# A change to a kernel

A Trainium2 kernel in raw Bass. Each change is traced through the code before it is run; then its result is given, and at the end why.

## The inputs

From the reference program:

~~~python
D_MODEL = 1024
BATCH = 1
SEQ = 256
DEPTH = 2
HEAD_DIM = 64
CHUNK = 64
Q_BLOCK = 128
N_HEADS_A = 8
N_HEADS_B = 8
N_HEADS_C = 8
N_HEADS_D = 8
N_KV_D = 2
LEFT_CHUNKS_C = 8
REL_CLIP = 128
WINDOW_D = 128
WINDOW_CHUNKS_D = WINDOW_D // CHUNK
D_FF = 2816
D_PLE = 256
EPS = 1e-6
NEG = -1e30
A_W = N_HEADS_A * HEAD_DIM
B_W = N_HEADS_B * HEAD_DIM
C_W = N_HEADS_C * HEAD_DIM
D_W = N_HEADS_D * HEAD_DIM
KV_W = N_KV_D * HEAD_DIM
MIX_EVEN = A_W + B_W
MIX_ODD = C_W + D_W
IN_EVEN = 3 * A_W + N_HEADS_A + 3 * B_W
IN_ODD = 3 * C_W + D_W + 2 * KV_W
kernel_name = 'hybrid_streaming_fox_sb_chunk_swa'
_drawn_inputs = setup_inputs
def setup_inputs(seed: int = 0) -> dict:
    key = jax.random.key(seed)
    ks = jax.random.split(key, 24)
    f32 = jnp.float32
    ne = (DEPTH + 1) // 2
    no = DEPTH // 2
    def w(k, shape, fan_in):
        return jax.random.normal(k, shape, f32) * fan_in ** -0.5
    def gain(k, shape):
        return 1.0 + 0.01 * jax.random.normal(k, shape, f32)
    return {
        'x': jax.random.normal(ks[0], (BATCH, SEQ, D_MODEL), f32),
        'p': jax.random.normal(ks[1], (DEPTH, BATCH, SEQ, D_PLE), f32),
        'ln_ffn1': gain(ks[2], (DEPTH, D_MODEL)),
        'w_ffn1_gu': w(ks[3], (DEPTH, D_MODEL, 2 * D_FF), D_MODEL),
        'w_ffn1_down': w(ks[4], (DEPTH, D_FF, D_MODEL), D_FF),
        'ln_mix': gain(ks[5], (DEPTH, D_MODEL)),
        'w_in_even': w(ks[6], (ne, D_MODEL, IN_EVEN), D_MODEL),
        'b_forget': 1.0 + 5.0 * jax.random.uniform(ks[7], (ne, N_HEADS_A), f32),
        'w_out_even': w(ks[8], (ne, MIX_EVEN, D_MODEL), MIX_EVEN),
        'w_in_odd': w(ks[9], (no, D_MODEL, IN_ODD), D_MODEL),
        'rel_bias': 0.1 * jax.random.normal(ks[10], (no, N_HEADS_C, 2 * REL_CLIP + 1), f32),
        'sinks': 0.5 * jax.random.normal(ks[11], (no, N_HEADS_D), f32),
        'w_out_odd': w(ks[12], (no, MIX_ODD, D_MODEL), MIX_ODD),
        'ln_ffn2': gain(ks[13], (DEPTH, D_MODEL)),
        'w_ffn2_gu': w(ks[14], (DEPTH, D_MODEL, 2 * D_FF), D_MODEL),
        'w_ffn2_down': w(ks[15], (DEPTH, D_FF, D_MODEL), D_FF),
        'ln_ple': gain(ks[16], (DEPTH, D_MODEL)),
        'w_ple_gate': w(ks[17], (DEPTH, D_MODEL, D_MODEL), D_MODEL),
        'w_ple_proj': w(ks[18], (DEPTH, D_PLE, D_MODEL), D_PLE),
        'ln_final': gain(ks[19], (D_MODEL,)),
    }
def setup_inputs(seed=0):
    import zlib
    import numpy as np
    out = dict(_drawn_inputs(seed))
    spreads = {}
    factors = {'ln_ffn1': 8.0,
     'ln_mix': 8.0,
     'rel_bias': 31.774,
     'sinks': 7.806,
     'ln_ffn2': 8.0,
     'ln_ple': 64.0,
     'ln_final': 32.215}
    for name, (base, spread) in spreads.items():
        noise = np.random.default_rng([zlib.crc32(name.encode()), seed]).standard_normal(out[name].shape)
        drawn = base * np.exp(spread * noise) if base else spread * noise
        out[name] = __import__('jax').numpy.asarray(drawn.astype(out[name].dtype))
    for name, factor in factors.items():
        out[name] = (out[name] * factor).astype(out[name].dtype)
    return out
~~~

## The kernel

This version passes the check below. Parts that the changes do not touch are left out, as marked.

~~~python
from contextlib import ExitStack
import concourse.bass as bass
from concourse import mybir
ALU = mybir.AluOpType
ACT = mybir.ActivationFunctionType
AX_X = mybir.AxisListType.X
F32 = mybir.dt.float32
F32R = mybir.dt.float32r
BF16 = mybir.dt.bfloat16
I32 = mybir.dt.int32
P = 128
D_MODEL, SEQ, D_FF, D_PLE, DEPTH = 1024, 256, 2816, 256, 2
HD = 64
HEADS = 8
GROUP_W = HEADS * HD
# ... lines 16 to 20 left out
TOK = SEQ // P
# ... lines 22 to 25 left out
W_FORGET = 256 + HEADS
SLOT = KD * W_FORGET
CH_DOWN = (KF // 2) * P
LOGITS = 3 * P
# ... lines 30 to 34 left out
        self.kind, self.layer, self.which, self.c0, self.chunks = kind, layer, which, c0, chunks
# ... lines 36 to 40 left out
    for layer in range(DEPTH):
# ... lines 42 to 53 left out
def in_tiles(layer):
    tiles = []
    chunk = 0
    for group in range(2):
        neg = not (layer == 0 and group == 1)
        scale = -SCALE if neg else SCALE
        if layer == 1 and group == 1:
            tiles.append((chunk, 0, "k", 4, 1.0))
            for t in range(TOK):
# ... lines 63 to 81 left out
PROJ_ROWS = [(t, half) for t in range(TOK) for half in range(2)]
GATE_ROWS = [(t, r) for t in range(TOK) for r in range(4)]
# ... lines 84 to 89 left out
def chunk_ends(phases):
    ends, T = [], 0
    for ph in phases:
# ... lines 93 to 102 left out
        elif ph.kind == "proj":
            ends.append(T + (len(PROJ_ROWS) if ph.layer == DEPTH - 1 else PLE_TILES.index(("p", KD - 1)) + 1))
        elif ph.kind == "gate" and ph.layer == DEPTH - 1:
            T += len(PROJ_ROWS) + len(GATE_ROWS)
            ends += [T] * ph.chunks
        elif ph.kind == "gate":
            ends += [T + PLE_TILES.index(("g", 2 * r + 1)) + 1 for r in range(ph.chunks)]
            T += len(PLE_TILES)
        else:
            ends += [T + 2 * r + 2 for r in range(ph.chunks)]
            T += 2 * ph.chunks
    return ends
def trunk(nc, x, p, ln_ffn1, w_ffn1_gu, w_ffn1_down, ln_mix, w_in_even, b_forget, w_out_even, w_in_odd,
          rel_bias, sinks, w_out_odd, ln_ffn2, w_ffn2_gu, w_ffn2_down, ln_ple, w_ple_gate, w_ple_proj,
          ln_final, out):
    phases, n_chunks = plan()
    n_ffn = 0
    for ph in phases:
        if ph.kind == "gu":
            ph.F0 = KF * n_ffn
            n_ffn += 1
        elif ph.kind == "down":
            ph.F0 = KF * (n_ffn - 1)
    tile_end = chunk_ends(phases)
    rel_scratch = nc.dram_tensor("rel_scratch", [HEADS, 3 * P], F32)
    with ExitStack() as ctx:
        def sb(name, shape, dt):
            return ctx.enter_context(nc.sbuf_tensor(name, shape, dt))
        def sem(name):
            return ctx.enter_context(nc.semaphore(name))
        xT = sb("xT", [P, KD, SEQ], F32)
        xsA = sb("xsA", [P, KD, 2, SEQ], F32R)
        raw = sb("raw", [P, RING, SLOT], F32)
        wsp = sb("wsp", [P, RING, 2, SLOT], F32R)
        with ExitStack() as region:
            osp = region.enter_context(nc.sbuf_tensor("osp", [P, KD, 2, SEQ], F32R))
            qT = region.enter_context(nc.sbuf_tensor("qT", [P, 8, SEQ], F32))
            kT = region.enter_context(nc.sbuf_tensor("kT", [P, 8, SEQ], F32))
            vN = region.enter_context(nc.sbuf_tensor("vN", [P, TOK, 2 * GROUP_W], F32))
        with ExitStack() as region:
            hankel = region.enter_context(nc.sbuf_tensor("hankel", [P, HEADS, 257], F32))
        with ExitStack() as region:
            xin = region.enter_context(nc.sbuf_tensor("xin", [P, TOK, D_MODEL], F32))
            gin = region.enter_context(nc.sbuf_tensor("gin", [P, P], F32))
            proj = region.enter_context(nc.sbuf_tensor("proj", [P, KD, SEQ], F32))
            yT = region.enter_context(nc.sbuf_tensor("yT", [P, KD, SEQ], F32))
            yN = region.enter_context(nc.sbuf_tensor("yN", [P, TOK, D_MODEL], F32))
# ... lines 150 to 155 stand in the diff
            gain_rows = region.enter_context(nc.sbuf_tensor("gain_rows", [P, D_MODEL], F32))
            region.enter_context(nc.sbuf_tensor("pin_pad", [P, 6 * 2 * SEQ - TOK * D_PLE - D_MODEL], F32))
            psp = region.enter_context(nc.sbuf_tensor("psp", [P, KPLE, 2, SEQ], F32R))
        bias = sb("bias", [P, HEADS, LOGITS], F32)
        probs = sb("probs", [P, 2, LOGITS + 2], F32)
        probsT = sb("probsT", [P, 4, LOGITS], F32)
        swa_scale = sb("swa_scale", [P, HEADS // 2], F32)
        mask_causal = sb("mask_causal", [P, LOGITS], F32)
        dist_swa = sb("dist_swa", [P, LOGITS], F32)
        mask_sb = sb("mask_sb", [P, P], BF16)
        identb = sb("identb", [P, P], BF16)
        ident = sb("ident", [P, P], F32)
        cumtri = sb("cumtri", [P, 2 * P], F32)
        negtri = sb("negtri", [P, P], F32)
        negones = sb("negones", [P, P], F32)
        gains = sb("gains", [P, (4 * DEPTH + 1) * KD], F32)
        gate_n = sb("gate_n", [P, 2, SEQ], F32)
        silu = sb("silu", [P, SEQ], F32)
        hidden = sb("hidden", [P, SEQ], F32)
        tile_s = sb("tile_s", [P, SEQ], F32)
        sq = sb("sq", [P, 2, SEQ], F32)
        cross = sq
        sqsum = sb("sqsum", [P, SEQ], F32)
        ssum = sb("ssum", [P, 2], F32)
        rstd = sb("rstd", [P, SEQ], F32)
        rdiag = sb("rdiag", [P, TOK, P], F32)
        var = sb("var", [P, 2], F32)
        nhalf = sb("nhalf", [P, 2], F32)
        rcol = sb("rcol", [P, 2], F32)
        rtmp = sb("rtmp", [P, 2], F32)
        row_sq = sb("row_sq", [P, len(GATE_ROWS)], F32)
        rfin = sb("rfin", [P, TOK], F32)
        bf = sb("bf", [P, HEADS], F32)
        nsink = sb("nsink", [P, HEADS], F32)
        fl = sb("fl", [P, TOK, HEADS], F32)
        fa = sb("fa", [P, TOK, HEADS], F32)
        logf = sb("logf", [P, TOK, HEADS], F32)
        fcum = sb("fcum", [P, TOK, HEADS], F32)
        negmax = sb("negmax", [P, 2, 2], F32)
        rowsum = sb("rowsum", [P, 4, 2], F32)
        rinv = sb("rinv", [P, 4, 2], F32)
        ps = ctx.enter_context(nc.psum_tensor("ps", [P, 8, 512], F32))
        BANK_S, BANK_PT, BANK_F = 4, 6, 7
        BANK_O = (3, 7)
        BANK_COL, BANK_ROW = 7, 6
        BANK_D = 4
        landed = [sem(f"landed{s}") for s in range(RING)]
        hi = sem("hi")
        lo = sem("lo")
        tile_done = sem("tile_done")
        in_g, in_p, in_small = sem("in_g"), sem("in_p"), sem("in_small")
        in_x = [sem(f"in_x{b}") for b in range(2)]
        in_g0, in_w0, x_turned, sq_nat = sem("in_g0"), sem("in_w0"), sem("x_turned"), sem("sq_nat")
        quarter_hi, quarter_lo = sem("quarter_hi"), sem("quarter_lo")
        in_rel, rel_out, rel_back, rel_ext = sem("in_rel"), sem("rel_out"), sem("rel_back"), sem("rel_ext")
        consts = sem("consts")
        dist_abs, dist_done = sem("dist_abs"), sem("dist_done")
        gains_t, gains_ready = sem("gains_t"), sem("gains_ready")
        gu_cross, gu_sum, gu_norm = sem("gu_cross"), sem("gu_sum"), sem("gu_norm")
        gu_silu, gu_prod, gu_hi, gu_lo = sem("gu_silu"), sem("gu_prod"), sem("gu_hi"), sem("gu_lo")
        resid, xs_hi, xs_lo = sem("resid"), sem("xs_hi"), sem("xs_lo")
        sq_ready, sq_added = sem("sq_ready"), sem("sq_added")
        col_done, row_done = sem("col_done"), sem("row_done")
        nstep, rcol_ready, rdiag_ready, rstd_ready = sem("nstep"), sem("rcol_ready"), sem("rdiag_ready"), sem("rstd_ready")
        qk_ready, v_ready = sem("qk_ready"), sem("v_ready")
        f_biased = sem("f_biased")
        f_step, f_act = sem("f_step"), sem("f_act")
        half_resid, tile_half = sem("half_resid"), sem("tile_half")
        fcum_done, fk_done, bias_ready = sem("fcum_done"), sem("fk_done"), sem("bias_ready")
        chunk_bias, chunk_mask = sem("chunk_bias"), sem("chunk_mask")
        sink_set = sem("sink_set")
# ... lines 227 to 232 stand in the diff
        p_t, p_hi, p_lo = sem("p_t"), sem("p_hi"), sem("p_lo")
        proj_ready, g_norm, g_sig, g_prod = sem("proj_ready"), sem("g_norm"), sem("g_sig"), sem("g_prod")
        in_gain, x_natural, row_gate, row_prod, row_sum = sem("in_gain"), sem("x_natural"), sem("row_gate"), sem("row_prod"), sem("row_sum")
        row_squared, row_scaled, rfin_ready = sem("row_squared"), sem("row_scaled"), sem("rfin_ready")
        y_low, y_high, stored = sem("y_low"), sem("y_high"), sem("stored")
        N_CONSTS, N_IDENT = 18, 2
        N_DIST = 4 + HEADS
        GU_START = 2
        WARM_GAINS, WARM_X, WARM_REST = 8, 2, 2
        X_BANK_0 = 4
        COPY_ORDER = (3, 0, 1, 2)
        def x_home(m):
            return X_BANK_0 + 2 * (m // 4) + m % 2, slice(m % 4 // 2 * SEQ, (m % 4 // 2 + 1) * SEQ)
        def row_bank(norm):
            return 7 if norm == 0 else BANK_ROW
        def quarter(q):
            first = CH // 2 + q * CH // 4
            return slice(first, first + CH // 4)
        def gu_bank(f):
            return 4 * (f // 2 % 2) + f % 2
        def gain(norm, m):
            col = (norm % 4) * DEPTH * KD + (norm // 4) * KD + m if norm < 4 * DEPTH else 4 * DEPTH * KD + m
            return gains[:, col:col + 1]
        def stream(norm):
            return xsB if norm == 4 else xsA
        heads = [(layer, group, h) for layer in range(DEPTH) for group in range(2) for h in range(HEADS)]
        is_sb = [layer == 0 and group == 1 for layer, group, h in heads]
        soft_no = [sum(not s for s in is_sb[:g]) for g in range(len(heads))]
        stick_no = [sum(is_sb[:g]) for g in range(len(heads))]
        def stick_bank(g):
            return BANK_S + stick_no[g] % 3
        def head_q(g):
            _, group, h = heads[g]
            r = HD * (h % 2)
            return slice(r, r + HD), 4 * group + h // 2
# ... lines 268 to 272 left out
        def keys_of(t):
            return slice(0, P) if t == 0 else slice(P, LOGITS)
# ... lines 275 to 284 left out
        SLOTS = 2 * HEADS + 3
# ... lines 286 to 291 left out
        def forget_heads(layer, n):
            return range(2 * (n - 8), 2 * (n - 7)) if layer == 0 and 8 <= n < 8 + HEADS // 2 else ()
# ... lines 294 to 310 left out
        def weight_source(ph, r):
# ... lines 312 to 320 left out
            if ph.kind == "in":
# ... lines 322 to 327 left out
                col = r * 256 + (HEADS if i == 0 and r >= 6 else 0)
# ... lines 329 to 335 left out
        block = ctx.enter_context(nc.Block())
        @block.sync
        def _(sp):
# ... lines 339 to 353 left out
            for ph in phases:
                c0 = ph.c0
                if ph.kind == "gu":
                    for r in range(RING):
                        load(ph, (r // 2, r % 2), c0 + r)
                    if c0 == 0:
                        sp.dma_start(bf[:], b_forget.broadcast_to([P, HEADS])).then_inc(in_small, 16)
                        sp.dma_start(nsink[:], sinks.broadcast_to([P, HEADS])).then_inc(in_small, 16)
                        sp.wait_ge(consts, N_CONSTS)
# ... lines 363 to 376 left out
            for t in range(TOK):
                sp.wait_ge(y_high, t + 1)
                sp.dma_start(out_rows[:, t, D_MODEL // 2:], yN[:, t, D_MODEL // 2:]).then_inc(stored, 16)
            sp.wait_ge(stored, 2 * 16 * TOK)
        @block.gpsimd
        def _(pool):
            made = [0]
            def const(ins):
                made[0] += 1
                ins.then_inc(consts, 1)
            def settle():
                pool.wait_ge(consts, made[0])
# ... lines 389 to 394 left out
            const(pool.memset(negtri[:], -1.0))
            const(pool.memset(negones[:], -1.0))
# ... lines 397 to 402 left out
            const(pool.affine_select(out=negtri[:], in_=negtri[:], fill=0.0, compare_op=ALU.is_ge,
# ... lines 404 to 415 left out
            assert made[0] == N_CONSTS, made[0]
            def squares(norm):
                for m in range(KD):
# ... lines 419 to 424 left out
                    else:
                        pool.wait_ge(sq_added, R)
                        pool.tensor_tensor(sqsum[:], sqsum[:], sq[:, R % 2], ALU.add).then_inc(sq_added, 1)
# ... lines 428 to 431 left out
            for h in range(HEADS):
# ... lines 433 to 440 left out
            for h in range(HEADS):
                g = 3 * HEADS + h
                pool.wait_ge(exp_done, 2 * (soft_no[g - 2] + 1))
                pool.tensor_copy(probs[:, g % 2, P:LOGITS + 2:2 * P + 1], nsink[:, h:h + 1].broadcast_to([P, TOK])).then_inc(sink_set, 1)
# ... lines 445 to 447 left out
        def _(act):
            ptr = [0]
            def split_unit(u, ph, lap=0):
# ... lines 451 to 459 left out
                act.activation(wsp[:, s, 0, half * n:(half + 1) * n], raw[:, s, half * n:(half + 1) * n],
                               ACT.Copy).then_inc(hi, 1)
# ... lines 462 to 468 left out
            def hidden_step(F, T, b, f, units):
                act.wait_ge(tile_done, T)
                act.activation(cross[:], ps[:, b:b + 3:2, SEQ:], ACT.Copy).then_inc(gu_cross, 1)
                units[0]()
                act.wait_ge(gu_norm, F + 1)
                act.activation(silu[:], gate_n[:, 0], ACT.Silu).then_inc(gu_silu, 1)
                units[1]()
                act.wait_ge(gu_prod, F + 1)
                act.activation(hff[:, f, 0, :], hidden[:], ACT.Copy).then_inc(gu_hi, 1)
# ... lines 478 to 506 left out
            def new_stream(norm, m):
                R = KD * norm + m
                act.wait_ge(resid, R + 1)
                act.activation(stream(norm)[:, m, 0, :], xT[:, m], ACT.Copy, scale=gain(norm, m)).then_inc(xs_hi, 1)
# ... lines 511 to 518 left out
            def first_copies(b):
                m = 4 * (b // 2) + b % 2
                act.wait_ge(xs_lo, KD)
                act.activation(xT[:, m:m + 3:2, :], ps[:, X_BANK_0 + b, :].rearrange("p (m t) -> p m t", m=2), ACT.Copy).then_inc(resid, 2)
            advance(1)
            act.wait_ge(gains_ready, 1)
            for m in range(KD):
                bank, cols = x_home(m)
                if m % 4 < 2:
                    act.wait_ge(x_turned, 2 * (m // 4) + m % 2 + 1)
                else:
                    act.wait_ge(xs_lo, m - 1)
                act.activation(xsA[:, m, 0, :], ps[:, bank, cols], ACT.Copy, scale=gain(0, m)).then_inc(xs_hi, 1)
                if m == 4:
                    act.wait_ge(landed[0], 16)
                    act.activation(wsp[:, 0, 0, quarter(0)], raw[:, 0, quarter(0)], ACT.Copy).then_inc(quarter_hi, 1)
                if m == 5:
                    act.activation(wsp[:, 0, 0, quarter(1)], raw[:, 0, quarter(1)], ACT.Copy).then_inc(hi, 1)
                    ptr[0] += 1
            advance(6)
            first_copies(COPY_ORDER[0])
            first_copies(COPY_ORDER[1])
            for t in range(TOK):
                act.activation(yN[:, t, :], xin[:, t, :], ACT.Square, accum_out=ssum[:, t:t + 1]).then_inc(sq_nat, 1)
            advance(7)
            first_copies(COPY_ORDER[2])
            advance(8)
            first_copies(COPY_ORDER[3])
            def down(ph, norm):
                for m in range(KD):
                    state["T"] += 1
                    new_stream(norm, m)
                    if m < KD - 1:
                        advance(2 * (ph.c0 + 2 * m + 6))
            def mixer_in(ph, norm):
                if ph.layer == 1:
                    act.wait_ge(tile_done, state["T"])
                    src = bass.AP(rel_scratch, 0, [[1, P], [3 * P, HEADS], [1, 257]])
# ... lines 557 to 562 stand in the diff
                            start, w = GROUP_W * group + 256 * j, 256
                        else:
                            t, start, w = idx, GROUP_W, P
                        act.wait_ge(rcol_ready, norm + 1)
                        act.activation(vN[:, t, start:start + w], ps[:, in_bank(n), 0:w], ACT.Copy,
                                       scale=rcol[:, t:t + 1]).then_inc(v_ready, 1)
                    if not slots(ph.layer, n):
                        advance(in_units(ph, n))
                    if ph.layer == 1 and (what, idx) == ("vd", 0):
                        act.wait_ge(*written(1, n - 1))
                        act.dma_start(kT[0:HD, 5, :], kT[HD:P, 4, :]).then_inc(k_swapped, 16)
                        act.dma_start(kT[HD:P, 5, :], kT[0:HD, 4, :]).then_inc(k_swapped, 16)
                    if ph.layer == 1 and n == 3:
                        act.wait_ge(rel_back, 16)
                        for col, far in ((0, P), (P, 2 * P), (2 * P, P)):
                            act.activation(bias[:, :, col:col + P], hankel[:, :, far:far - P:-1], ACT.Copy,
                                           scale=-1.0).then_inc(chunk_bias, 1)
                    if ph.layer == 0 and n == FORGET_TILE + 1:
                        nc.scalar.preload_act_table_set("natural_log_exp_and_others")
                        act.wait_ge(f_step, 2)
                        act.activation(fa[:], fa[:], ACT.Exp, scale=-1.0).then_inc(f_act, 1)
                        act.wait_ge(f_act, 1)
                        act.activation(fa[:], fa[:], ACT.Ln, bias=1.0).then_inc(f_act, 1)
                    for i in slots(ph.layer, n):
                        attention_step(ph.layer, i)
                        advance(in_units(ph, n))
            def weights_of(g):
                s, b, swa = g % 2, soft_no[g], g >= 3 * HEADS
                if swa:
                    act.wait_ge(sink_set, g - 3 * HEADS + 1)
                for t in range(TOK):
                    act.wait_ge(logits_ready, 2 * b + t + 1)
                    row = probs[:, s, prob_cols(t, swa)]
                    act.activation(row, row, ACT.Exp, bias=negmax[:, s, t:t + 1], scale=-1.0,
                                   accum_out=rowsum[:, g % 4, t:t + 1]).then_inc(exp_done, 1)
            def attention_step(layer, i):
                first, n = 2 * HEADS * layer, 2 * HEADS
                g = first + i
                if 4 <= i and i % 2 == 0:
                    pair = (g - 4) // 2
                    act.wait_ge(pv_done, 2 * pair + 2)
                    act.activation(osp[:, pair % KD, 0, :], ps[:, BANK_O[pair % 2], 0:SEQ], ACT.Copy).then_inc(os_hi, 1)
                if 1 <= i <= n and not is_sb[g - 1]:
# ... lines 606 to 609 left out
                    act.activation(probsT[:, (g - 1) % 4], ps[:, BANK_PT, 0:LOGITS], ACT.Copy).then_inc(pt_ready, 1)
                if 1 <= i <= n and is_sb[g - 1]:
                    k = stick_no[g - 1]
# ... lines 613 to 615 left out
                    act.activation(probsT[:, (g - 1) % 4], ps[:, stick_bank(g - 1), 0:LOGITS], ACT.Exp).then_inc(sb_a, 1)
                if i < n and i % 2 == 0 and is_sb[g]:
                    for e in (g, g + 1):
                        k = stick_no[e]
                        row = probs[:, e % 2, 0:LOGITS]
                        act.wait_ge(sb_abs, k + 1)
                        act.activation(row, row, ACT.Exp, scale=-1.0).then_inc(sb_e, 1)
                        act.wait_ge(sb_e, k + 1)
                        act.activation(row, row, ACT.Ln, bias=1.0).then_inc(sb_log, 1)
# ... lines 625 to 627 left out
            def mixer_out(ph, norm):
# ... lines 629 to 633 left out
                act.wait_ge(pv_done, 2 * HEADS * (ph.layer + 1))
# ... lines 635 to 642 left out
                act.activation(psp[:, :, 0, :], ps[:, 5, :].rearrange("p (k t) -> p k t", k=KPLE), ACT.Copy).then_inc(p_hi, 1)
# ... lines 644 to 656 left out
            def ple_rows(ph_proj):
                advance(2 * (ph_proj.c0 + 2) + 1)
                for i, (t, half) in enumerate(PROJ_ROWS):
                    next_tile()
                    act.activation(proj[:, 4 * t + 2 * half:4 * t + 2 * half + 2, :],
                                   ps[:, ROW_BANKS[i % 3], :].rearrange("p (r n) -> p r n", r=2), ACT.Copy).then_inc(proj_ready, 2)
                    advance(ptr[0] + (0, 1, 0, 2)[i])
                nc.scalar.preload_act_table_set("sigmoid_and_others")
                def squared(i):
                    t, r = GATE_ROWS[i]
# ... lines 667 to 669 left out
                    act.activation(sq[:, i % 2], yT[:, i], ACT.Square, accum_out=row_sq[:, i:i + 1]).then_inc(row_squared, 1)
                def scaled(t):
                    act.wait_ge(rfin_ready, t + 1)
                    act.wait_ge(row_scaled, 4 * t + 2)
                    act.activation(yN[:, t, 0:D_MODEL // 2], yN[:, t, 0:D_MODEL // 2], ACT.Copy, scale=rfin[:, t:t + 1]).then_inc(y_low, 1)
# ... lines 675 to 677 left out
                for i, (t, r) in enumerate(GATE_ROWS):
# ... lines 679 to 681 left out
                    act.activation(gate_n[:, i % 2], ps[:, ROW_BANKS[(i + 1) % 3], 0:SEQ], ACT.Sigmoid, scale=rcol[:, t:t + 1]).then_inc(row_gate, 1)
# ... lines 683 to 687 left out
                squared(len(GATE_ROWS) - 1)
# ... lines 689 to 707 left out
        def _(dve):
            ptr = [0]
            def split_unit(u, ph, lap=0):
# ... lines 711 to 714 left out
                dve.tensor_tensor(wsp[:, s, 1, sl], raw[:, s, sl], wsp[:, s, 0, sl].bitcast(F32), ALU.subtract).then_inc(lo, 1)
# ... lines 716 to 722 left out
            def hidden_step(F, T, b, f, units):
                dve.wait_ge(tile_done, T)
                dve.wait_ge(gu_cross, F + 1)
                dve.tensor_tensor(cross[:], ps[:, b:b + 3:2, 0:SEQ], cross[:], ALU.add).then_inc(gu_sum, 1)
                dve.wait_ge(gu_sum, F + 1 + GU_START)
                dve.tensor_tensor(gate_n[:], cross[:], rstd[:].unsqueeze(1).broadcast_to([P, 2, SEQ]),
# ... lines 729 to 732 left out
                dve.tensor_tensor(hidden[:], silu[:], gate_n[:, 1], ALU.mult).then_inc(gu_prod, 1)
# ... lines 734 to 736 left out
                dve.tensor_tensor(hff[:, f, 1, :], hidden[:], hff[:, f, 0, :].bitcast(F32), ALU.subtract).then_inc(gu_lo, 1)
# ... lines 738 to 765 left out
            def low_part(norm, m):
# ... lines 767 to 770 left out
                dve.scalar_tensor_tensor(xs[:, m, 1, :], xT[:, m], gain(norm, m), xs[:, m, 0, :].bitcast(F32),
                                         ALU.mult, ALU.subtract).then_inc(xs_lo, 1)
            def inverse_root(norm, ahead=0):
# ... lines 774 to 779 left out
                else:
                    dve.wait_ge(sq_nat, TOK)
                sums = ps[:, BANK_COL, 0:TOK] if norm else ssum[:]
                step(dve.tensor_scalar(var[:], sums, 1.0 / D_MODEL, EPS, ALU.mult, ALU.add))
# ... lines 784 to 786 left out
                step(dve.tensor_scalar(rcol[:].bitcast(I32), rcol[:].bitcast(I32), -1.0, float(MAGIC), ALU.mult, ALU.add))
                for turn in range(3):
                    step(dve.tensor_tensor(rtmp[:], rcol[:], rcol[:], ALU.mult))
                    step(dve.tensor_tensor(rtmp[:], rtmp[:], nhalf[:], ALU.mult))
                    last = dve.scalar_tensor_tensor(rcol[:], rtmp[:], 1.5, rcol[:], ALU.add, ALU.mult)
# ... lines 792 to 797 left out
                for t in range(TOK):
# ... lines 799 to 808 left out
            for m in range(KD):
                dve.wait_ge(xs_hi, m + 1)
                bank, cols = x_home(m)
                dve.scalar_tensor_tensor(xsA[:, m, 1, :], ps[:, bank, cols], gain(0, m), xsA[:, m, 0, :].bitcast(F32),
                                         ALU.mult, ALU.subtract).then_inc(xs_lo, 1)
                if m == 4:
                    dve.wait_ge(quarter_hi, 1)
                    dve.tensor_tensor(wsp[:, 0, 1, quarter(0)], raw[:, 0, quarter(0)], wsp[:, 0, 0, quarter(0)].bitcast(F32),
                                      ALU.subtract).then_inc(quarter_lo, 1)
                if m == 5:
                    dve.wait_ge(hi, 2)
                    dve.tensor_tensor(wsp[:, 0, 1, quarter(1)], raw[:, 0, quarter(1)], wsp[:, 0, 0, quarter(1)].bitcast(F32),
                                      ALU.subtract).then_inc(lo, 1)
# ... lines 822 to 827 left out
            def bias_table():
                dve.wait_ge(in_rel, 16)
                dve.tensor_copy(rel_sb[:, 257:], rel_sb[:, 256:257].broadcast_to([HEADS, 3 * P - 257])).then_inc(rel_ext, 1)
            def mixer_constants():
                dve.wait_ge(consts, N_CONSTS)
# ... lines 833 to 835 left out
            def down(ph, norm):
                dve.wait_ge(resid, KD)
                for m in range(KD):
                    next_tile()
                    dve.scalar_tensor_tensor(tile_s[:], ps[:, BANK_D + m % 2, 0:SEQ], 0.5, xT[:, m], ALU.mult, ALU.add).then_inc(tile_half, 1)
                    state["h"] += 1
                    dve.wait_ge(tile_half, state["h"])
                    dve.scalar_tensor_tensor(xT[:, m], ps[:, BANK_D + m % 2, SEQ:], 0.5, tile_s[:], ALU.mult, ALU.add).then_inc(resid, 1)
# ... lines 844 to 848 left out
            def forget_gate():
                for t in range(TOK):
                    n = FORGET_TILE + t
                    dve.wait_ge(*written(0, n))
                    dve.scalar_tensor_tensor(fl[:, t], ps[:, in_bank(n), 256:W_FORGET], rcol[:, t:t + 1], bf[:], ALU.mult, ALU.add).then_inc(f_biased, 1)
                dve.wait_ge(f_biased, TOK)
                dve.tensor_scalar(fa[:].bitcast(I32), fl[:].bitcast(I32), NO_SIGN, None, ALU.bitwise_and).then_inc(f_step, 1)
                dve.wait_ge(f_act, 2)
                dve.scalar_tensor_tensor(logf[:], fl[:], 0.0, fa[:], ALU.min, ALU.subtract).then_inc(f_step, 1)
            def mixer_in(ph, norm):
                for n, (chunk, col, what, idx, scale) in enumerate(IN_TILES[ph.layer]):
# ... lines 860 to 873 left out
                    if ph.layer == 0 and n == FORGET_SUMS:
                        dve.wait_ge(fcum_done, 1)
                        dve.tensor_copy(fcum[:], ps[:, BANK_F, 0:TOK * HEADS].rearrange("p (t h) -> p t h", t=TOK)).then_inc(f_step, 1)
                        dve.wait_ge(f_step, 4)
                    for h in forget_heads(ph.layer, n):
                        dve.wait_ge(fk_done, h + 1)
                        fk = ps[:, BANK_S + h % 2, 0:SEQ]
                        dve.scalar_tensor_tensor(bias[:, h, 0:P], fk[:, 0:P], fcum[:, 0, h:h + 1], mask_causal[:, 0:P],
                                                 ALU.subtract, ALU.add)
                        dve.scalar_tensor_tensor(bias[:, h, P:], fk, fcum[:, 1, h:h + 1], mask_causal[:, P:],
                                                 ALU.subtract, ALU.add).then_inc(bias_ready, 1)
                    for i in slots(ph.layer, n):
                        attention_step(ph.layer, i, in_units(ph, n - 1))
            def buffers_free(g):
                dve.wait_ge(scores_done, g + 1)
                if g >= 2:
                    if is_sb[g - 2]:
                        dve.wait_ge(incl_done, stick_no[g - 2] + 1)
                    else:
                        dve.wait_ge(pt_done, soft_no[g - 2] + 1)
            def logits(g):
                layer, _, h = heads[g]
                s, swa = g % 2, g >= 3 * HEADS
                buffers_free(g)
                if layer == 0:
                    dve.wait_ge(bias_ready, h + 1)
                B, slope, start = (dist_swa, 2.0 ** -(h + 1), nsink[:, h:h + 1]) if swa else (bias[:, h], 1.0, 3e38)
                for t in range(TOK):
                    dve.tensor_tensor_reduce(probs[:, s, prob_cols(t)], ps[:, BANK_S + s, keys_of(t)], B[:, keys_of(t)], slope, start,
                                             ALU.add, ALU.min, negmax[:, s, t:t + 1]).then_inc(logits_ready, 1)
            def normalise(g):
                s, slot = g % 2, g % 4
                dve.wait_ge(exp_done, 2 * (soft_no[g] + 1))
                dve.reciprocal(rinv[:, slot], rowsum[:, slot]).then_inc(norm_step, 1)
                dve.wait_ge(norm_step, soft_no[g] + 1)
                for t in range(TOK):
                    last = dve.tensor_scalar(probs[:, s, prob_cols(t)], probs[:, s, prob_cols(t)], rinv[:, slot, t:t + 1], None, ALU.mult)
                last.then_inc(probs_ready, 1)
            def attention_step(layer, i, units):
                first, n = 2 * HEADS * layer, 2 * HEADS
                if layer == 1 and i == 0:
                    dve.wait_ge(chunk_mask, 2)
                g = first + i
                def low_of_values():
                    if 4 <= i and i % 2 == 0:
                        pair = (g - 4) // 2
                        dve.wait_ge(os_hi, pair + 1)
                        dve.tensor_tensor(osp[:, pair % KD, 1, :], ps[:, BANK_O[pair % 2], 0:SEQ], osp[:, pair % KD, 0, :].bitcast(F32),
                                          ALU.subtract).then_inc(os_lo, 1)
                def stick_abs(e):
# ... lines 924 to 933 stand in the diff
                    stick_abs(g + 1)
                    advance(units)
                    stick_sp(g)
                elif i < n and is_sb[g]:
                    stick_sp(g)
                    advance(units)
                elif i < n and i % 2 == 0:
                    logits(g)
                    low_of_values()
                    logits(g + 1)
                    advance(units)
                    normalise(g)
                elif i < n:
                    normalise(g)
                    advance(units)
                else:
                    low_of_values()
                    advance(units)
            def mixer_out(ph, norm):
                for m in range(KD):
                    for i in out_slots(ph.layer, m):
                        attention_step(ph.layer, i, 2 * (ph.c0 + RING) - (m == 0))
                    next_tile()
                    dve.tensor_tensor(xT[:, m], ps[:, out_bank(ph.layer, m), 0:SEQ], xT[:, m], ALU.add).then_inc(half_resid, 1)
                    advance(2 * (ph.c0 + RING))
                for m in range(KD):
                    next_tile()
                    dve.wait_ge(half_resid, KD * ph.layer + m + 1)
                    dve.tensor_tensor(xT[:, m], ps[:, out_bank(ph.layer, KD + m), 0:SEQ], xT[:, m], ALU.add).then_inc(resid, 1)
                    if m:
                        low_part(norm, m - 1)
                    advance(2 * (ph.c0 + RING) + m // 2)
                low_part(norm, KD - 1)
                advance(2 * (ph.c0 + RING + 2))
                dve.wait_ge(p_hi, ph.layer + 1)
                dve.tensor_tensor(psp[:, :, 1, :], ps[:, 5, :].rearrange("p (k t) -> p k t", k=KPLE),
                                  psp[:, :, 0, :].bitcast(F32), ALU.subtract).then_inc(p_lo, 1)
            def ple(ph_proj, norm):
# ... lines 972 to 977 left out
                for m in range(KD):
# ... lines 979 to 985 left out
                    dve.tensor_tensor(xT[:, m], xT[:, m], silu[:], ALU.add).then_inc(resid, 1)
# ... lines 987 to 990 left out
            def ple_rows(ph_proj):
# ... lines 992 to 1000 left out
                def final_root(t):
                    v, y, tmp, half = var[:, t:t + 1], rfin[:, t:t + 1], rtmp[:, t:t + 1], nhalf[:, t:t + 1]
                    sums = [row_sq[:, 4 * t + r:4 * t + r + 1] for r in range(4)]
                    dve.wait_ge(row_squared, 4 * t + 3)
                    step(dve.tensor_scalar(tmp, sums[0], sums[1], sums[2], ALU.add, ALU.add))
                    step(dve.tensor_scalar(tmp, tmp, D_MODEL * EPS, None, ALU.add))
                    dve.wait_ge(row_squared, 4 * t + 4)
                    step(dve.tensor_scalar(v, sums[3], tmp, 1.0 / D_MODEL, ALU.add, ALU.mult))
# ... lines 1009 to 1011 left out
                    step(dve.tensor_scalar(y.bitcast(I32), y.bitcast(I32), -1.0, float(MAGIC), ALU.mult, ALU.add))
                    for turn in range(3):
                        step(dve.tensor_scalar(tmp, y, y, half, ALU.mult, ALU.mult))
                        last = dve.tensor_scalar(y, tmp, 1.5, y, ALU.add, ALU.mult)
# ... lines 1016 to 1024 left out
                for i, (t, r) in enumerate(GATE_ROWS):
                    cols = slice(r * SEQ, (r + 1) * SEQ)
                    g = gate_n[:, i % 2]
# ... lines 1028 to 1032 left out
                    dve.tensor_tensor(yT[:, i, :], x_nat, g, ALU.add).then_inc(row_sum, 1)
# ... lines 1034 to 1066 left out
        def _(pe):
# ... lines 1068 to 1098 left out
            def column_sums(norm):
# ... lines 1100 to 1102 left out
                for t in range(TOK):
# ... lines 1104 to 1106 left out
            def spread_rows(norm):
                if norm == 2 or norm == 6:
                    pe.wait_ge(pt_ready, soft_no[-1] + 1 if norm == 6 else HEADS)
                for t in range(TOK):
                    pe.wait_ge(rdiag_ready, 2 * norm + t + 1)
                    mm = pe.matmul(ps[:, row_bank(norm), t * P:(t + 1) * P], negones[:], rdiag[:, t], start=True, stop=True)
# ... lines 1113 to 1245 left out
            def forget_sums():
                tri, ones = cumtri[:, 0:P], cumtri[:, P:]
                pe.wait_ge(f_step, 3)
                pe.matmul(ps[:, BANK_F, 0:HEADS], tri, logf[:, 0], start=True, stop=True)
                pe.matmul(ps[:, BANK_F, HEADS:2 * HEADS], ones, logf[:, 0], start=True, stop=False)
                pe.matmul(ps[:, BANK_F, HEADS:2 * HEADS], tri, logf[:, 1], start=False, stop=True).then_inc(fcum_done, 1)
            def forget_keys(h):
# ... lines 1253 to 1256 left out
                pe.matmul(ps[:, bank, 0:SEQ], logf[:, 0, h:h + 1].broadcast_to([P, P]), cumtri[:], start=False, stop=True,
                          skip_group_check=True).then_inc(fk_done, 1)
# ... lines 1259 to 1284 left out
            def stick_pair(g):
# ... lines 1286 to 1288 left out
                if stick_no[g] == 0:
                    pe.wait_ge(logits_ready, 2 * (soft_no[g - 1] + 1))
                else:
                    pe.wait_ge(sb_a, stick_no[g] - 1)
                if stick_no[g] == 2:
                    pe.wait_ge(pt_ready, soft_no[g])
                pair = [(ps[:, stick_bank(e)],) + head_q(e) for e in (g, g + 1)]
                for S, rows, qt in pair:
                    pe.matmul(S.rearrange("p (a b) -> p a b", a=2)[:, :, 0:P], identb[:], mask_sb[:].unsqueeze(1).broadcast_to([P, 2, P]),
                              start=True, stop=True)
                for S, rows, qt in pair:
                    pe.matmul(S[:, 0:SEQ], kT[rows, qt, 0:P], qT[rows, qt, :], start=False, stop=True, skip_group_check=True)
                for S, rows, qt in pair:
                    pe.matmul(S[:, 2 * P:LOGITS], kT[rows, qt, P:SEQ], qT[rows, qt, P:SEQ], start=False, stop=True,
                              skip_group_check=True).then_inc(scores_done, 1)
            def scores_pair(g):
                layer, group, h = heads[g]
                kinds = [("q", head_q(g)[1])] + [("k", 4 if layer == 1 and group == 1 else head_k(g))]
                pe.wait_ge(*last_written(layer, lambda what, idx: (what, idx) in kinds))
                if layer == 1 and group == 1:
                    pe.wait_ge(k_swapped, 32)
                if g >= 2:
                    if is_sb[g - 1]:
                        pe.wait_ge(sb_a, stick_no[g - 1] + 1)
                    else:
                        pe.wait_ge(logits_ready, 2 * (soft_no[g - 1] + 1))
                for t, sl, keys in ((0, slice(0, P), P), (1, slice(P, LOGITS), SEQ)):
                    for e in (g, g + 1):
                        rows, qt = head_q(e)
                        mm = pe.matmul(ps[:, BANK_S + e % 2, sl], qT[rows, qt, t * P:(t + 1) * P], kT[rows, head_k(e), 0:keys],
                                       start=True, stop=True)
                        if t == 1:
                            mm.then_inc(scores_done, 1)
            def middle(g):
                s = g % 2
                if not is_sb[g]:
                    pe.wait_ge(probs_ready, soft_no[g] + 1)
                    if soft_no[g]:
                        pe.wait_ge(pt_ready, soft_no[g])
                    for b in range(3):
# ... lines 1329 to 1338 stand in the diff
                if layer == 1 and group == 1:
                    pe.wait_ge(*last_written(layer, lambda what, idx: what == "vd"))
                else:
                    pe.wait_ge(*last_written(layer, lambda what, idx: what == "v" and idx[:2] == (group, h // 4)))
                if is_sb[g]:
                    pe.wait_ge(sb_a, stick_no[g] + 2)
                else:
                    pe.wait_ge(pt_ready, soft_no[g] + 2)
                pair = g // 2
                if pair % KD < 2:
                    reuse(BANK_O[pair % 2])
                else:
                    pe.wait_ge(os_lo, pair - 1)
                for e in (g, g + 1):
                    rows = slice(HD * (e % 2), HD * (e % 2 + 1))
                    pe.matmul(ps[rows, BANK_O[pair % 2], 0:SEQ], vN[:, 0, head_v(e):head_v(e) + HD], probsT[:, e % 4, 0:SEQ],
                              start=True, stop=False)
                for e in (g, g + 1):
                    rows = slice(HD * (e % 2), HD * (e % 2 + 1))
                    pe.matmul(ps[rows, BANK_O[pair % 2], P:SEQ], vN[:, 1, head_v(e):head_v(e) + HD], probsT[:, e % 4, SEQ:LOGITS],
                              start=False, stop=True).then_inc(pv_done, 1)
            def attention_step(layer, i, norm, tile=None):
                first, n = 2 * HEADS * layer, 2 * HEADS
                g = first + i
                if i == 0:
                    pe.wait_ge(rstd_ready, norm + 1)
                    if layer == 0:
                        pe.wait_ge(bias_ready, HEADS)
                        pe.wait_ge(f_step, 4)
                    else:
                        pe.wait_ge(p_lo, 1)
                if i >= 4 and i % 2 == 0:
                    values_pair(g - 4)
                if i < n and i % 2 == 0:
                    if is_sb[g]:
# ... lines 1374 to 1396 left out
            def mixer_out(ph, norm):
# ... lines 1398 to 1402 left out
                for m in range(KD):
                    out_half(ph, m, 1, norm)
                    if m == 5:
                        pe.wait_ge(in_p, 16 * (ph.layer + 1))
                        for k in range(KPLE):
                            for t in range(TOK):
# ... lines 1409 to 1433 left out
            def ple_rows(ph_proj, ph_gate, norm):
# ... lines 1435 to 1453 left out
                for t in range(TOK):
# ... lines 1455 to 1458 left out
                for i, (t, r) in enumerate(GATE_ROWS):
# ... lines 1460 to 1465 left out
            pe.wait_ge(consts, N_IDENT)
# ... lines 1467 to 1474 left out
            for b in range(2):
                pe.wait_ge(in_x[b], 16)
                for m in (4 * b, 4 * b + 2, 4 * b + 1, 4 * b + 3):
                    bank, cols = x_home(m)
                    for t in range(TOK):
# ... lines 1480 to 1492 left out
            pe.wait_ge(consts, N_CONSTS)
# ... lines 1494 to 1528 left out
~~~

## The check

Each version is built for the chip and then run in the instruction-level simulator with its race detector on. The run must end, and the outputs must be finite and agree with the reference within bounds. A version can fail by a data race, a semaphore race, a deadlock, NaN or inf, wrong values, a read of memory that it has not written, or a refusal by the build. The simulator fills memory that was never written with NaN and refuses most reads of bytes that still belong to an earlier tile.

## Change 1, to the kernel above

~~~diff
--- before.py
+++ after.py
@@ -150,6 +150,11 @@
             rel_sb = region.enter_context(nc.sbuf_tensor("rel_sb", [HEADS, 3 * P], F32))
         hff = sb("hff", [P, KF, 2, SEQ], F32R)
         with ExitStack() as region:
+            sp_high = region.enter_context(nc.sbuf_tensor("sp_high", [P, 2, LOGITS], F32R))
+            sp_low = region.enter_context(nc.sbuf_tensor("sp_low", [P, 2, LOGITS], F32R))
+            negtri_r = region.enter_context(nc.sbuf_tensor("negtri_r", [P, P], F32R))
+            negones_r = region.enter_context(nc.sbuf_tensor("negones_r", [P, P], F32R))
+        with ExitStack() as region:
             xsB = region.enter_context(nc.sbuf_tensor("xsB", [P, KD, 2, SEQ], F32R))
         with ExitStack() as region:
             pin = region.enter_context(nc.sbuf_tensor("pin", [P, TOK, D_PLE], F32))
@@ -227,6 +232,7 @@
         k_swapped = sem("k_swapped")
         scores_done, logits_ready = sem("scores_done"), sem("logits_ready")
         exp_done, pt_done, pt_ready = sem("exp_done"), sem("pt_done"), sem("pt_ready")
+        tri_ready, sb_high, sb_rest = sem("tri_ready"), sem("sb_high"), sem("sb_rest")
         sb_abs, sb_e, sb_log, sb_sp, incl_done, sb_a = sem("sb_abs"), sem("sb_e"), sem("sb_log"), sem("sb_sp"), sem("incl_done"), sem("sb_a")
         norm_step, probs_ready, pv_done = sem("norm_step"), sem("probs_ready"), sem("pv_done")
         os_hi, os_lo = sem("os_hi"), sem("os_lo")
@@ -557,6 +563,10 @@
                     act.dma_start(hankel[:], src).then_inc(rel_back, 16)
                 for n, (chunk, col, what, idx, scale) in enumerate(IN_TILES[ph.layer]):
                     next_tile()
+                    if ph.layer == 0 and n == 0:
+                        act.wait_ge(consts, N_CONSTS)
+                        act.activation(negtri_r[:], negtri[:], ACT.Copy).then_inc(tri_ready, 1)
+                        act.activation(negones_r[:], negones[:], ACT.Copy).then_inc(tri_ready, 1)
                     if is_v(what):
                         if what == "v":
                             group, j, t = idx
@@ -924,10 +934,17 @@
                     buffers_free(e)
                     dve.tensor_scalar(probs[:, e % 2, 0:LOGITS].bitcast(I32), ps[:, stick_bank(e), 0:LOGITS].bitcast(I32), NO_SIGN, None,
                                       ALU.bitwise_and).then_inc(sb_abs, 1)
+                rest = gate_n[:].rearrange("p a b -> p (a b)")[:, 0:LOGITS]
                 def stick_sp(e):
                     row = probs[:, e % 2, 0:LOGITS]
                     dve.wait_ge(sb_log, stick_no[e] + 1)
-                    dve.scalar_tensor_tensor(row, ps[:, stick_bank(e), 0:LOGITS], 0.0, row, ALU.max, ALU.add).then_inc(sb_sp, 1)
+                    high, low = sp_high[:, e % 2], sp_low[:, e % 2]
+                    S = ps[:, stick_bank(e), 0:LOGITS]
+                    dve.scalar_tensor_tensor(high, S, 0.0, row, ALU.max, ALU.add).then_inc(sb_high, 1)
+                    dve.wait_ge(sb_high, stick_no[e] + 1)
+                    dve.scalar_tensor_tensor(rest, S, 0.0, high.bitcast(F32), ALU.max, ALU.subtract).then_inc(sb_rest, 1)
+                    dve.wait_ge(sb_rest, stick_no[e] + 1)
+                    dve.tensor_tensor(low, rest, row, ALU.add).then_inc(sb_sp, 1)
                 if i < n and is_sb[g] and i % 2 == 0:
                     stick_abs(g)
                     low_of_values()
@@ -1329,10 +1346,16 @@
                         mm = pe.transpose(ps[:, BANK_PT, b * P:(b + 1) * P], probs[:, s, prob_block(b)], ident[:])
                     mm.then_inc(pt_done, 1)
                 else:
-                    S, sp_ = ps[:, stick_bank(g)], probs[:, s]
+                    S, high, low = ps[:, stick_bank(g)], sp_high[:, s], sp_low[:, s]
+                    tri, ones = negtri_r[:], negones_r[:]
+                    if stick_no[g] == 0:
+                        pe.wait_ge(tri_ready, 2)
+                    pe.wait_ge(sb_rest, stick_no[g] + 1)
+                    pe.matmul(S[:, 0:LOGITS], tri, high, start=False, stop=True, skip_group_check=True)
                     pe.wait_ge(sb_sp, stick_no[g] + 1)
-                    pe.matmul(S[:, 0:LOGITS], negtri[:], sp_[:, 0:LOGITS], start=False, stop=True, skip_group_check=True)
-                    pe.matmul(S[:, P:SEQ], negones[:], sp_[:, SEQ:LOGITS], start=False, stop=True,
+                    pe.matmul(S[:, 0:LOGITS], tri, low, start=False, stop=True, skip_group_check=True)
+                    pe.matmul(S[:, P:SEQ], ones, high[:, SEQ:LOGITS], start=False, stop=True, skip_group_check=True)
+                    pe.matmul(S[:, P:SEQ], ones, low[:, SEQ:LOGITS], start=False, stop=True,
                               skip_group_check=True).then_inc(incl_done, 1)
             def values_pair(g):
                 layer, group, h = heads[g]
~~~

### Trace

1. The diff, hunk by hunk.
- Hunk 1: a temporary SBUF region after `hff` with `sp_high` and `sp_low` ([P, 2, 384] F32R, 3072 B each per partition) and `negtri_r` and `negones_r` ([P, P] F32R, 512 B each).
- Hunk 2: semaphores `tri_ready`, `sb_high`, `sb_rest`.
- Hunk 3: in ACT `mixer_in`, layer 0, n = 0, two copies fill `negtri_r` and `negones_r`.
- Hunk 4: `stick_sp` makes high, rest and low with three DVE instructions; `rest` is a view of `gate_n` (512 elements, 384 used).
- Hunk 5: PE `middle` for stick heads runs four F32R matmuls in place of two F32 ones into `stick_bank(g)`.

2. Addresses. Each `with ExitStack() as region:` frees its tensors on exit, so the next allocation starts at the same byte. `hff` is permanent; call the byte after it B. The new region takes `sp_high` B+0..3072, `sp_low` B+3072..6144, `negtri_r` B+6144..6656, `negones_r` B+6656..7168, and is then released. `xsB` takes B+0..16384 and is released. The pin region is 2048 + 4096 + 6144 + 4096 = 16384 B and is released. The next permanent tensor is `bias = sb("bias", [P, HEADS, LOGITS], F32)`, at B+0..12288. The padding formula confirms this layout: `pin`, `gain_rows` and `pin_pad` together are 6*2*256*4 = 12288 B, exactly `bias`. The peak of permanent space is unchanged.

3. Which part of `bias` does the region share? One head is 384*4 = 1536 B. `sp_high` covers heads 0 and 1, `sp_low` heads 2 and 3. Head 4 begins at B+6144, so `negtri_r` is `bias[:, 4, 0:128]` and `negones_r` is `bias[:, 4, 128:256]`.

4. Are `sp_high` and `sp_low` harmed by that overlap? Layer 0 `bias` is read by DVE `logits` for group 0, g = 0..7. Stick heads are g = 8..15, and `stick_sp` runs on the same DVE queue after those reads. Layer 1 rewrites `bias` on ACT at n = 3, later than the stick heads through the following phases. Live ranges of these two pieces do not meet the layer 0 bias values.

5. Do the triangle copies stay intact? They are written at layer 0, n = 0: `act.activation(negtri_r[:], negtri[:], ACT.Copy)`. Next writer of the bytes: `forget_heads(layer, n)` returns `range(2 * (n - 8), 2 * (n - 7))` for 8 <= n < 12. Then n = 8 gives heads 0, 1; n = 9 gives 2, 3; n = 10 gives 4, 5; n = 11 gives 6, 7. At n = 10, h = 4, DVE executes `dve.scalar_tensor_tensor(bias[:, h, 0:P], fk[:, 0:P], fcum[:, 0, h:h + 1], mask_causal[:, 0:P], ...)`, which replaces all 512 B of `negtri_r`, and the second instruction replaces `bias[:, 4, 128:384]`, which includes all of `negones_r`. No printed line writes `negtri_r` again. The first stick head waits `tri_ready` 2, which was met long before, and reads the bias of head 4.

6. Is this a race first? The ACT copies precede the ACT `Exp` and `Ln` of the forget gate on ACT's queue; the Trainium skill's TensorE and PSUM pages describe ScalarE as strict FIFO. DVE waits `f_act` 2, raises `f_step` to 3, PE waits that in `forget_sums`, and DVE then waits `fk_done` before writing bias. That orders the copy before the overwrite. On the reading side, PE at i = 0 has `pe.wait_ge(bias_ready, HEADS)`, so all eight bias heads are complete before any attention. Both conflicts are ordered: the result is determinate wrong contents.

7. What numbers enter the matmul? In group 0 the scores carry `-SCALE`, the reduction is `ALU.min`, and the weights are Exp with `scale=-1.0`. So rows are negated logits and a masked key must have a large positive value. `bias[k, 4, m]` for the first query block therefore holds a large positive mask for key m > query k. The line that sets the mask magnitude is left out, but it must suppress Exp weights after sign reversal.

8. The matmul gives out[m, n] += sum over k of lhsT[k, m] * sp[k, n], with lhsT now the bias. `high` is max(S, 0) + log(1 + exp(-|S|)), a softplus: about 0.7 where the score is near zero, and 0 where `mask_sb` made S hugely negative. For query n = 127 and m = 64, keys k = 0..63 are visible, and each contributes (large positive) * softplus. The intended coefficient was -1 or 0. Even a mask of only 1e4 adds hundreds of thousands to S[64, 127]; the `low` product restores only a small remainder.

9. ACT then executes `act.activation(probsT[:, (g - 1) % 4], ps[:, stick_bank(g - 1), 0:LOGITS], ACT.Exp)`. No clamp is printed here. An fp32 Exp overflows above roughly 88, so `probsT` gets inf. `values_pair` multiplies inf by signed `vN` values and sums them, giving inf or NaN in `BANK_O`, and `os_lo` then subtracts inf from inf, which is NaN. This goes into `osp` and the residual.

10. Hunk 4's order. `high` is read after `sb_high` k+1, `rest` after `sb_rest` k+1. With k = 0 both are 1; for the last stick head, k = 7, both are 8. Each stick head increments each semaphore once. `row` is still read by the third instruction, but PE waits `sb_sp` before its `incl_done`, and `buffers_free(e + 2)` waits `incl_done` of e before reuse of `probs`, `sp_high` and `sp_low`. `rest` for the next head is written by DVE behind `dve.wait_ge(sb_high, stick_no[e] + 1)`, whose increment comes after DVE's preceding `low` read and so covers it. `gate_n` is otherwise used in FFN and PLE code, apart from the stick heads.

11. Hunk 5's early matmul. It starts after `sb_rest`, so both DVE reads of that PSUM bank in `stick_sp` are complete, and `low` reads only SBUF. ACT's Exp of the bank belongs after the inclusive sums. The four matmuls issue in order and only the last increments `incl_done`, which suffices because matmuls complete in program order. Widths are 384 and 128, within one bank. Operands are both F32R in SBUF. The contraction is 128 partitions. No collision appears here.

12. Ranking. Counts and order of the split close. The certain fault is the life of `negtri_r` and `negones_r`: written at n = 0, overwritten by `bias` head 4 at n = 10, read at the first stick head, on every schedule. Masks of large positive size replace 0 coefficients and feed an unclamped Exp, so the forecast is inf or NaN on the way; finite wrong values are the lesser alternative. A race is less likely because the semaphore chain orders both conflicts.

Verdict before the run: it produces NaN or inf (chance of passing: 3 in 100).

### Result

The version read memory that it had not written, or went out of bounds.

~~~text
RuntimeError: Attempt to read data for sbuf tensor negtri_r (id: 24) accessed memory that's potentially conflicting with
  - bias (line 130, 
~~~

## Trying a fix

Step 5 found this fault: the refused `negtri_r` read meets `bias` head 4 on its bytes. The copies need bytes idle throughout layer 0's mixer, likely `hff`'s last 4096 B beyond `vN`. `sp_high` shares `pin`'s bytes, whose load is left out, so it moves too.

~~~diff
--- before.py
+++ after.py
@@ -140,4 +140,7 @@
             kT = region.enter_context(nc.sbuf_tensor("kT", [P, 8, SEQ], F32))
             vN = region.enter_context(nc.sbuf_tensor("vN", [P, TOK, 2 * GROUP_W], F32))
+            sp_high = region.enter_context(nc.sbuf_tensor("sp_high", [P, 2, LOGITS], F32R))
+            negtri_r = region.enter_context(nc.sbuf_tensor("negtri_r", [P, P], F32R))
+            negones_r = region.enter_context(nc.sbuf_tensor("negones_r", [P, P], F32R))
         with ExitStack() as region:
             hankel = region.enter_context(nc.sbuf_tensor("hankel", [P, HEADS, 257], F32))
@@ -151,8 +154,6 @@
         hff = sb("hff", [P, KF, 2, SEQ], F32R)
         with ExitStack() as region:
-            sp_high = region.enter_context(nc.sbuf_tensor("sp_high", [P, 2, LOGITS], F32R))
+            region.enter_context(nc.sbuf_tensor("sp_pad", [P, 2, LOGITS], F32))
             sp_low = region.enter_context(nc.sbuf_tensor("sp_low", [P, 2, LOGITS], F32R))
-            negtri_r = region.enter_context(nc.sbuf_tensor("negtri_r", [P, P], F32R))
-            negones_r = region.enter_context(nc.sbuf_tensor("negones_r", [P, P], F32R))
         with ExitStack() as region:
             xsB = region.enter_context(nc.sbuf_tensor("xsB", [P, KD, 2, SEQ], F32R))
~~~

With `KD` 8 and `KF` 22, likely values, the first region grows from 40960 to 45056 B, exactly `hff`, so the peak stays. The down matmuls read `hff` before the first mixer tile, and the next FFN rewrites it after the stick heads. `sp_low` keeps its bytes, clear of `pin` behind `sp_pad`. The remaining risk is a fault in the split that the refusal hid, or an unseen user of those bytes. Chance of passing: 83 in 100.

The patched version passed the check.

The pass confirms the new places for the two copies and that the split, kept whole, fits the check; the patched version was not run on a chip. The patch cures the fault and adds no waits. It uses up the spare bytes of `hff` past the first region's old end; with `KD` 8, whose line is left out, that region now reaches 45056 B. Moving `sp_high` away from `pin` was a guess at a left-out load, and no run tested it alone. `sp_low` still shares `bias` heads 2 and 3.

## Why change 1 failed

The deciding rule is the check's own: most reads of bytes that still belong to another tensor are refused, however well the accesses are ordered. Before the change the matmuls read `negtri[:]` and `negones[:]`, permanent tensors with bytes of their own, so no write to `bias` could reach them. A chip would be harmed too: the code puts bias numbers where -1 and 0 are expected (not run).

The trace in hindsight. The cause was reached, but the forecast outcome was wrong: it named inf or NaN, and the result is a refused read. Steps 2, 3 and 5 decided the cause and hold when recounted. Step 12 is false where it says "the forecast is inf or NaN on the way": the check refuses the read, so the run stops before this matmul's product and the Exp that would read it. The verdict is false for the same reason. Steps 7 to 9 lean on a mask size that is left out and stay not run. The refusal left the split order of steps 10 and 11 untested; the patched version keeps that order and passed.

To carry over. When a change adds tensors in a released SBUF region, lay every other tensor that shares those bytes over them, permanent or in another region, and list its writers between the new tensor's fill and last read. If an ordered write falls there and the bytes are read without a new fill, expect the checker's refused read before any numeric effect.
